# HGRN and RG-LRU mixing block with top-2 routed experts, fp32

A Trainium2 kernel in raw Bass, and a series of changes to it. Each change is traced through the code, then its result is given.

The kernel normalises 520 token rows, projects them, mixes them through two recurrences, and sends each row to two of 32 experts. The expert part runs `rounds` times; in each round gpsimd gathers rows from `xn_dram` into `XG`, the tensor engine transposes and multiplies, the scalar and vector engines apply the gate and copy the result to `YO`, and gpsimd scatters it to `ye_dram`. Most expert buffers have two slots, chosen by the parity of the expert. The sync engine loads expert weights and, after the last round, reads `ye_dram` back for the final combination. All order between engines comes from semaphores with counted thresholds, most of them one step per expert.

## The inputs

The reference program's inputs, by name, type and shape:

~~~text
x_prompt: float32 [1, 512, 1024]
x_sample: float32 [8, 1, 1024]
state_hgrn: float32 [1, 8, 4, 128, 128]
state_rglru: float32 [1, 8, 512]
state_conv: float32 [1, 8, 3, 512]
lower_bounds: float32 [2, 512]
ln1_g: float32 [1, 1024]
w_in: float32 [1, 1024, 3072]
hgrn_norm_g: float32 [1, 512]
conv_w: float32 [1, 4, 512]
conv_b: float32 [1, 512]
lru_wx: float32 [1, 8, 64, 64]
lru_bx: float32 [1, 512]
lru_wa: float32 [1, 8, 64, 64]
lru_ba: float32 [1, 512]
lru_lambda: float32 [1, 512]
w_out: float32 [1, 1024, 1024]
ln2_g: float32 [1, 1024]
router_wg: float32 [1, 1024, 4]
router_bg: float32 [1, 4]
router_we: float32 [1, 4, 1024, 8]
router_be: float32 [1, 4, 8]
exp_w1: float32 [1, 32, 1024, 256]
exp_w3: float32 [1, 32, 1024, 256]
exp_w2: float32 [1, 32, 256, 1024]
final_g: float32 [1024]
~~~

## The kernel

This version passes the check below. Parts that the changes do not touch are left out, as marked.

~~~python
from contextlib import ExitStack
from math import pi, sqrt
import concourse.bass as bass
from concourse import mybir
F32 = mybir.dt.float32
I32 = mybir.dt.int32
U32 = mybir.dt.uint32
ALU = mybir.AluOpType
ACT = mybir.ActivationFunctionType
AX_X = mybir.AxisListType.X
P = 128
D = 1024
SEQ, NS = 512, 8
TOK = SEQ + NS
HALF = TOK // 2
KD = D // P
NH = 4
CH = SEQ // P
NT = CH + 1
ROWS = [P] * CH + [NS]
GROUPS, PER_GROUP = 4, 8
NE = GROUPS * PER_GROUP
FE = 256
NR = 3
BIG = 4096
EPS = 1e-6
SUB = 32
LB, HGG, CW, CB, BX, BA, LAM, H0 = 0, 8, 12, 28, 32, 36, 40, 44
NPAR = H0 + NS * NH
V_FA, V_FB, V_NFB, V_C, V_NC, V_BX, V_BA, V_HG, V_T0, V_T1, V_T2, V_T3 = range(0, 48, 4)
XR, FX, Q, V, GR, G = 4, 1, 0, 2, 5, 3
ORDER = [XR, FX, Q, V, GR, G]
def rotation():
    r = []
    for i in range(NT):
        r += [("xt", i, 0), ("xt", i, 1)]
    r += [("par", 0), ("par", 1)]
    for name in ("xr", "fx"):
# ... lines 39 to 57 left out
ROT = rotation()
def build(nc, x_prompt, x_sample, state_hgrn, state_rglru, state_conv, lower_bounds, ln1_g, w_in,
          hgrn_norm_g, conv_w, conv_b, lru_wx, lru_bx, lru_wa, lru_ba, lru_lambda, w_out, ln2_g,
          router_wg, router_bg, router_we, router_be, exp_w1, exp_w3, exp_w2, final_g,
          y_prompt, y_sample, hgrn_p, rglru_p, conv_p, hgrn_s, rglru_s, conv_s):
    xn_dram = nc.dram_tensor("xn_rows", (TOK, D), F32).ap()
    ye_dram = nc.dram_tensor("expert_rows", (2 * TOK, D), F32).ap()
    def x_rows(i):
        return x_prompt[0, i * P:(i + 1) * P, :] if i < CH else x_sample.rearrange("b s d -> (b s) d")
    def y_rows(i):
        return y_prompt[0, i * P:(i + 1) * P, :] if i < CH else y_sample.rearrange("b s d -> (b s) d")
    with ExitStack() as ctx:
        def sb(name, shape, dt=F32):
            return ctx.enter_context(nc.sbuf_tensor(name, shape, dt))
        def sem(name):
            return ctx.enter_context(nc.semaphore(name))
        X = sb("X", [P, NT, D])
        XS = sb("XS", [P, 2, D])
        XNT = sb("XNT", [P, KD, TOK])
        WC = sb("WC", [P, 2, KD, 512])
# ... lines 78 to 86 left out
        GY = sb("GY", [P, 2 * NH, TOK])
        Vt = sb("Vt", [P, CH, 512])
        Vs = sb("Vs", [NS, 512])
        T = sb("T", [P, 2, 6, 512])
        TN = T[:, 0, 0:5, :].rearrange("p a t -> p (a t)")[:, 0:NH * TOK].rearrange("p (m t) -> p m t", m=NH)
        A2 = T[:, 1, 0:5, :].rearrange("p a t -> p (a t)")[:, 0:NH * TOK].rearrange("p (m t) -> p m t", m=NH)
        SC = SLOT0[:, 0:1024].rearrange("p (a c t) -> p a c t", a=2, c=CH)
        S = SLOT0[:, 1024:2048].rearrange("p (a c t) -> p a c t", a=2, c=CH)
        KT = SLOT0[:, 2048:2560].rearrange("p (c t) -> p c t", c=CH)
        NB = SLOT0[:, 2560:3072]
        SST = XS[:, 1, :].rearrange("p (a t) -> p a t", a=2)
        SKV = XS[:, 0, 0:512]
        OS = sb("OS", [P, NH * NS])
        OSB = sb("OSB", [P, NH * NS])
        AC = sb("AC", [P, NH, CH])
        PROW = sb("PROW", [NPAR, P])
        CROW = sb("CROW", [NS * 3 * NH, P])
        PARAM = sb("PARAM", [P, NPAR])
        CVT = sb("CVT", [P, NS * 3 * NH])
        VEC = sb("VEC", [P, 48])
        G1 = sb("G1", [P, KD])
        G2 = sb("G2", [P, KD])
        BDX = sb("BDX", [P, NH, P])
        BDA = sb("BDA", [P, NH, P])
        TAIL = BDX[0:11, :, :].rearrange("p m t -> p (m t)")
        HTAIL = BDA[0:9, :, :].rearrange("p m t -> p (m t)")
        SSQ = sb("SSQ", [P, NT])
        RSTD = sb("RSTD", [P, NT])
        EPSC = sb("EPSC", [P, 1])
        IDENT = sb("IDENT", [P, P])
        MEAN128 = sb("MEAN128", [P, P])
        ONES = sb("ONES", [P, P])
        LTRI = sb("LTRI", [P, P])
        CMASK = sb("CMASK", [P, P])
        RESET = sb("RESET", [P, CH, P])
        SCR = sb("SCR", [P, 8, NS])
        V_FLAT = Vt[:, :, :].rearrange("p c t -> p (c t)")
        used = [0]
        def over_v(shape):
            n = 1
            for x in shape[1:]:
                n *= x
            v = V_FLAT[:, used[0]:used[0] + n]
            used[0] += n
            if len(shape) == 3:
                return v.rearrange("p (a b) -> p a b", a=shape[1])
            return v.rearrange("p (k a b) -> p k a b", k=shape[1], a=shape[2])
        WGt = sb("WGt", [P, KD * GROUPS])
        WEt = sb("WEt", [P, GROUPS, KD * PER_GROUP])
        WR = sb("WR", [P, KD, GROUPS + NE])
        RB = sb("RB", [P, GROUPS + NE])
        LG = over_v([P, NT, GROUPS + NE])
        L8 = over_v([P, NT, 8])
        TOP = over_v([P, NT, 8])
        TIX = sb("TIX", [P, NT, 8], U32)
        GIX = sb("GIX", [P, NT])
        GEX = over_v([P, NT, GROUPS])
        PTOP = sb("PTOP", [P, NT])
        LSEL = over_v([P, NT, NE])
        LMSK = over_v([P, NT, NE])
        EIX = sb("EIX", [P, NT, 2])
        OH = over_v([P, 2, NT, NE])
        OHV = over_v([P, 2, NT, NE])
        RANK = sb("RANK", [P, 2, NT])
        WK = sb("WK", [P, 2, NT])
        CNT = sb("CNT", [P, 2])
        NRND = sb("NRND", [P, 1], I32)
        IOI = SLOT1[:, 2 * NH * TOK:2 * NH * TOK + 2 * NE + P + 2 * NT].bitcast(I32)
        IOF = sb("IOF", [P, NE + NE + P + 2 * NT])
# ... lines 156 to 158 left out
        PM = over_v([P, 2, P])
        DSTI = sb("DSTI", [P, NE + 1], I32)
        SRCI = sb("SRCI", [P, NE + 1], I32)
        GIDX = sb("GIDX", [P, 2, 1], I32)
        SIDX = sb("SIDX", [P, 2, 1], I32)
        XG = [T[:, j, 0:2, :].rearrange("p a t -> p (a t)") for j in range(2)]
        YO = [T[:, j, 2:4, :].rearrange("p a t -> p (a t)") for j in range(2)]
        GYF = GY[:, :, :].rearrange("p m t -> p (m t)")
        XGT = [GYF[:, 1024 * j:1024 * (j + 1)].rearrange("p (k t) -> p k t", k=KD) for j in range(2)]
        HS = [GYF[:, 2048 + FE * j:2048 + FE * (j + 1)] for j in range(2)]
        HG = [GYF[:, 2560 + FE * j:2560 + FE * (j + 1)] for j in range(2)]
        HT = [GYF[:, 3072 + FE * j:3072 + FE * (j + 1)].rearrange("p (j t) -> p j t", j=2) for j in range(2)]
# ... lines 171 to 173 left out
        YE = [XNT[:, 0:4, 0:512], XNT[:, 4:8, 0:512]]
        FGB = WC[:, 0, 0:2, :].rearrange("p a t -> p (a t)")
        OUT = [WC[:, 0, 2:4, :].rearrange("p a t -> p (a t)"), WC[:, 0, 4:6, :].rearrange("p a t -> p (a t)")]
        PS = [ctx.enter_context(nc.psum_tensor(f"ps{b}", [P, 512], F32)) for b in range(8)]
        B_OS, B_SD, B_SL, B_KV, B_O = 3, 4, 5, 6, 7
# ... lines 179 to 184 left out
        s_rt = sem("router_weights_in")
        s_written = [sem(f"rot_written{i}") for i in range(NR)]
        s_read = [sem(f"rot_read{i}") for i in range(NR)]
        s_const = sem("constants_made")
# ... lines 189 to 237 left out
        s_tail = sem("tails_ready")
        s_small_out = sem("small_outputs_written")
        s_hp = sem("hgrn_state_written")
        s_xn = [sem(f"xn_rows_written{i}") for i in range(2)]
# ... lines 242 to 246 left out
        s_pm = sem("slot_onehot_ready")
        s_pmu = sem("slot_onehot_used")
        s_tab = sem("table_written")
        s_tabr = sem("table_ready")
        s_tabs = sem("table_step")
        s_turn = sem("pool_turns")
        s_gi = sem("gather_index_copied")
        s_si = sem("scatter_index_copied")
        s_xg = [sem(f"rows_gathered{i}") for i in range(2)]
        s_ys = [sem(f"rows_scattered{i}") for i in range(2)]
        s_w13 = [sem(f"w13_in{i}") for i in range(2)]
        s_w2 = [sem(f"w2_in{i}") for i in range(2)]
        s_tw = sem("xg_transposed")
        s_xgt = sem("xgt_ready")
        s_hw = sem("h_written")
        s_silu = sem("silu_done")
        s_hg = sem("h_gated")
        s_htw = sem("h_transposed")
        s_ht = sem("ht_ready")
        s_yw = sem("y_written")
        s_ya = sem("y_half_a_read")
        s_yd = sem("y_half_b_read")
        s_rdone = sem("round_done")
        s_fg = sem("final_gain_in")
        s_ye = [sem(f"expert_rows_in{i}") for i in range(2)]
# ... lines 272 to 275 left out
        def claim(pe, name):
            bank, use = ROT[name]
            if use > 0:
                pe.wait_ge(s_read[bank], use)
            return PS[bank]
        def written(ins, name):
            ins.then_inc(s_written[ROT[name][0]], 1)
        def await_ps(eng, name):
            bank, use = ROT[name]
            eng.wait_ge(s_written[bank], use + 1)
            return PS[bank]
        def read(ins, name):
            ins.then_inc(s_read[ROT[name][0]], 1)
        def await_read(eng, name):
            eng.wait_ge(s_read[ROT[name][0]], ROT[name][1] + 1)
        def bc(ap, axis, n):
            ap = ap.unsqueeze(axis)
            shape = list(ap.shape)
            shape[axis] = n
            return ap.to_broadcast(shape)
        def col(v, m):
            return VEC[:, v + m:v + m + 1]
        block = ctx.enter_context(nc.Block())
        @block.sync
        def _(sp):
# ... lines 301 to 310 left out
            def load_w13(e, p):
                sp.dma_start(W1[p], exp_w1[0, e].rearrange("(p k) f -> p k f", k=KD)).then_inc(s_w13[p], 16)
                sp.dma_start(W3[p], exp_w3[0, e].rearrange("(p k) f -> p k f", k=KD)).then_inc(s_w13[p], 16)
            def load_w2(e, p):
                sp.dma_start(W2[p], exp_w2[0, e].rearrange("(p j) d -> p j d", j=2)).then_inc(s_w2[p], 16)
            def first(p):
                load_w13(p, p)
                load_w2(p, p)
# ... lines 319 to 322 left out
            for c in range(NT):
                sp.wait_ge(s_xs, NT + c + 1)
                sp.dma_start(xn_dram[c * P:c * P + ROWS[c], :], XS[0:ROWS[c], c % 2, :]).then_inc(s_xn[c % 2], 16)
            sp.wait_ge(s_rnd, 1)
            rounds = sp.value_load(NRND[0:1, 0:1], min_val=1, max_val=5)
            with sp.Fori(0, rounds) as r:
                with sp.If(r > 0):
                    for p in range(2):
                        sp.wait_ge(s_hw, r * NE)
                        load_w13(p, p)
                        sp.wait_ge(s_yw, r * NE)
                        load_w2(p, p)
                with sp.Fori(0, NE // 2 - 1) as i:
                    for p in range(2):
                        n = r * NE + i * 2 + p
                        e = i * 2 + p + 2
                        sp.wait_ge(s_hw, n + 1)
                        load_w13(e, p)
                        sp.wait_ge(s_yw, n + 1)
                        load_w2(e, p)
            sp.dma_start(FGB, final_g.rearrange("(a d) -> a d", a=1).partition_broadcast(P)).then_inc(s_fg, 16)
            sp.wait_ge(s_rdone, rounds)
            ye_v = ye_dram.rearrange("(t k) d -> t (k d)", k=2)
            for c in range(NT):
                if c >= 2:
                    sp.wait_ge(s_cmb, 2 * (c - 1))
                sp.dma_start(YE[c % 2][0:ROWS[c]], ye_v[c * P:c * P + ROWS[c], :].rearrange("t (a d) -> t a d", a=4)).then_inc(s_ye[c % 2], 16)
                if c >= 1:
                    sp.wait_ge(s_fin, c)
                    sp.dma_start(y_rows(c - 1), OUT[(c - 1) % 2][0:ROWS[c - 1]]).then_inc(s_out[(c - 1) % 2], 16)
            sp.wait_ge(s_fin, NT)
            sp.dma_start(y_rows(NT - 1), OUT[(NT - 1) % 2][0:NS]).then_inc(s_out[(NT - 1) % 2], 16)
            sp.wait_ge(s_out[0], 16 * 3)
            sp.wait_ge(s_out[1], 16 * 2)
        @block.gpsimd
        def _(pool):
            step = [0]
            def chain(ins):
                step[0] += 1
                ins.then_inc(s_pool, 1)
                pool.wait_ge(s_pool, step[0])
            chain(pool.memset(IDENT[:], 0.0))
            pool.affine_select(out=IDENT[:], in_=IDENT[:], compare_op=ALU.not_equal, fill=1.0, base=0,
# ... lines 366 to 374 left out
            def load_state(b):
                pool.dma_start(SST[:, b % 2, :].rearrange("p (h e) -> p h e", h=NH), st_v[b]).then_inc(s_sin[b % 2], 16)
# ... lines 377 to 392 left out
            chain(pool.iota(IOI[:, 2 * NE:2 * NE + P], [[1, P]], base=0, channel_multiplier=0))
            pool.iota(IOI[:, 2 * NE + P:], [[2 * P, NT], [1, 2]], base=-BIG, channel_multiplier=2).then_inc(s_const, 1)
            pool.wait_ge(s_xst, NT)
            load_state(0)
            load_state(1)
            pool.dma_start(conv_s[0, :, 0:2, :], state_conv[0, :, 1:3, :]).then_inc(s_small_out, 16)
            pool.wait_ge(s_tail, 1)
            pool.dma_start(conv_p[0, 0], TAIL[0:3, :]).then_inc(s_small_out, 16)
            pool.dma_start(conv_s[0, :, 2, :], TAIL[3:11, :]).then_inc(s_small_out, 16)
            for b in range(NS):
                pool.wait_ge(s_sst, b + 1)
                pool.dma_start(so_v[b], SST[:, b % 2, :].rearrange("p (h e) -> p h e", h=NH)).then_inc(s_sout[b % 2], 16)
                if b + 2 < NS:
                    pool.wait_ge(s_sout[b % 2], 16 * (b // 2 + 1))
                    pool.wait_ge(s_osw, b + 1)
                    load_state(b + 2)
                if b % 2 == 1:
                    h = b // 2
                    pool.wait_ge(s_s, CH * (h + 1))
                    pool.dma_start(hgrn_p[0, 0, h], S[:, h % 2, CH - 1, :]).then_inc(s_hp, 16)
            pool.wait_ge(s_tail, 2)
            pool.dma_start(rglru_p[0], HTAIL[0:1, :]).then_inc(s_small_out, 16)
            pool.dma_start(rglru_s[0], HTAIL[1:9, :]).then_inc(s_small_out, 16)
            pool.wait_ge(s_hp, 16 * NH)
            pool.wait_ge(s_y, NH + 1)
            pool.memset(XG[0], 0.0).then_inc(s_zero, 1)
            pool.memset(XG[1], 0.0).then_inc(s_zero, 1)
            pool.wait_ge(s_zero, 2)
            pool.wait_ge(s_xn[0], 16 * 3)
            pool.wait_ge(s_xn[1], 16 * 2)
            pool.wait_ge(s_rnd, 1)
            rounds = pool.value_load(NRND[0:1, 0:1], min_val=1, max_val=5)
            def gather(n, e, p):
                pool.wait_ge(s_tw, n - 1)
                pool.sem_inc(s_turn, 1)
                pool.tensor_copy(GIDX[:, p, :], SRCI[:, e]).then_inc(s_gi, 1)
                pool.wait_ge(s_gi, n + 1)
                pool.sem_inc(s_turn, 1)
                pool.indirect_dma_start(out=XG[p], out_offset=None, in_=xn_dram,
                                        in_offset=bass.IndirectOffsetOnAxis(ap=GIDX[:, p, :].bitcast(U32), axis=0),
                                        bounds_check=TOK - 1, oob_is_err=False).then_inc(s_xg[p], 16)
            def scatter(n, e, p, use):
                pool.wait_ge(s_ys[p], 16 * use)
                pool.sem_inc(s_turn, 1)
                pool.tensor_copy(SIDX[:, p, :], DSTI[:, e]).then_inc(s_si, 1)
                pool.wait_ge(s_si, n + 1)
                pool.wait_ge(s_ya, n + 1)
                pool.wait_ge(s_yd, n + 1)
                pool.sem_inc(s_turn, 1)
                pool.indirect_dma_start(out=ye_dram, out_offset=bass.IndirectOffsetOnAxis(ap=SIDX[:, p, :].bitcast(U32), axis=0),
                                        in_=YO[p], in_offset=None,
                                        bounds_check=2 * TOK - 1, oob_is_err=False).then_inc(s_ys[p], 16)
            with pool.Fori(0, rounds) as r:
                base = r * NE
                pool.wait_ge(s_tabr, r + 1)
                pool.sem_inc(s_turn, 1)
                for e in range(2):
                    pool.tensor_copy(GIDX[:, e, :], SRCI[:, e:e + 1]).then_inc(s_gi, 1)
                    pool.wait_ge(s_gi, base + e + 1)
                    pool.sem_inc(s_turn, 1)
                    pool.indirect_dma_start(out=XG[e], out_offset=None, in_=xn_dram,
                                            in_offset=bass.IndirectOffsetOnAxis(ap=GIDX[:, e, :].bitcast(U32), axis=0),
                                            bounds_check=TOK - 1, oob_is_err=False).then_inc(s_xg[e], 16)
                with pool.Fori(0, NE // 2 - 1) as i:
                    for p in range(2):
                        e = i * 2 + p
                        gather(base + e + 2, bass.ds(e + 2, 1), p)
                        scatter(base + e, bass.ds(e, 1), p, r * (NE // 2) + i)
                for p in range(2):
                    e = NE - 2 + p
                    scatter(base + e, slice(e, e + 1), p, r * (NE // 2) + NE // 2 - 1)
                pool.wait_ge(s_ys[0], (r + 1) * (NE // 2 * 16))
                pool.wait_ge(s_ys[1], (r + 1) * (NE // 2 * 16))
                pool.sem_inc(s_rdone, 1)
            pool.wait_ge(s_small_out, 16 * 5)
            pool.wait_ge(s_sout[0], 16 * 4)
            pool.wait_ge(s_sout[1], 16 * 4)
        @block.scalar
        def _(act):
            rows = [(lower_bounds, LB, 8), (hgrn_norm_g, HGG, 4), (conv_w[0], CW, 16), (conv_b, CB, 4), (lru_bx, BX, 4),
                    (lru_ba, BA, 4), (lru_lambda, LAM, 4), (state_rglru[0], H0, NS * NH)]
            act.dma_start(G1[:], ln1_g[0].rearrange("(p k) -> p k", k=KD)).then_inc(s_gain, 16)
            for src, at, n in rows:
                act.dma_start(PROW[at:at + n, :], src.rearrange("a (m p) -> (a m) p", p=P)).then_inc(s_par, 16)
            act.dma_start(CROW[:], state_conv[0].rearrange("b w (m p) -> (b w m) p", p=P)).then_inc(s_par, 16)
            act.dma_start(G2[:], ln2_g[0].rearrange("(p k) -> p k", k=KD)).then_inc(s_gain, 16)
            act.dma_start(WGt[:], router_wg[0].rearrange("(p k) g -> p (k g)", k=KD)).then_inc(s_rt, 16)
            act.dma_start(WEt[:], router_we[0].rearrange("g (p k) e -> p g (k e)", k=KD)).then_inc(s_rt, 16)
            act.dma_start(RB[:, 0:GROUPS], router_bg[0:1, :].to_broadcast([P, GROUPS])).then_inc(s_rt, 16)
            act.dma_start(RB[:, GROUPS:], router_be.rearrange("a g e -> a (g e)").to_broadcast([P, NE])).then_inc(s_rt, 16)
            act.wait_ge(s_init, 3)
            for i in range(NT):
                act.wait_ge(s_x[i], 16)
                if i >= 2:
                    act.wait_ge(s_ssq, i - 1)
                act.activation(XS[0:ROWS[i], i % 2, :], X[0:ROWS[i], i, :], ACT.Square,
# ... lines 489 to 501 left out
            def halves(name, m, dst, off, func, **kw):
                for h in range(2):
                    ps = await_ps(act, (name, m, h))
                    read(act.activation(dst[:, m, off + h * HALF:off + (h + 1) * HALF], ps[:, 0:HALF], func, **kw),
                         (name, m, h))
# ... lines 507 to 539 left out
            def square_o(h):
                act.wait_ge(s_o, h + 1)
                if h >= 1:
                    act.wait_ge(s_rs, 2 * h)
                    act.wait_ge(s_yn, h)
                act.activation(NB, PS[B_O][:, :], ACT.Square).then_inc(s_osq, 1)
            def head_rstd(h):
                ps = await_ps(act, ("mean", h))
                read(act.activation(NB, ps[:, :], ACT.Ln, bias=EPSC[:]), ("mean", h))
                await_read(act, ("mean", h))
                act.activation(NB, NB, ACT.Exp, scale=-0.5).then_inc(s_rs, 2)
# ... lines 551 to 596 left out
                act.activation(XS[0:n, c % 2, :], X[0:n, c, :], ACT.Square, accum_out=SSQ[0:n, c:c + 1]).then_inc(s_ssq, 1)
                act.wait_ge(s_ssq, NT + c + 1)
                act.activation(RSTD[0:n, c:c + 1], SSQ[0:n, c:c + 1], ACT.Ln, scale=1.0 / D, bias=EPSC[0:n, :]).then_inc(s_rstd, 1)
                act.wait_ge(s_rstd, 3 + 2 * c)
                act.activation(RSTD[0:n, c:c + 1], RSTD[0:n, c:c + 1], ACT.Exp, scale=-0.5).then_inc(s_rstd, 1)
                act.wait_ge(s_rstd, 4 + 2 * c)
                act.activation(XS[0:n, c % 2, :], X[0:n, c, :], ACT.Copy, scale=RSTD[0:n, c:c + 1]).then_inc(s_xs, 1)
            act.wait_ge(s_rexp, 1)
            act.activation(GEX[:], GEX[:], ACT.Exp).then_inc(s_rexp, 1)
            act.wait_ge(s_rexp, 3)
            act.activation(WK[:, 1, :], WK[:, 1, :], ACT.Exp).then_inc(s_rexp, 1)
            act.wait_ge(s_rnd, 1)
            rounds = act.value_load(NRND[0:1, 0:1], min_val=1, max_val=5)
            def silu(n, p):
                act.wait_ge(s_hw, n + 1)
                act.activation(HS[p], PS[2 + p][:, 0:FE], ACT.Silu).then_inc(s_silu, 1)
            def ht_copy(n, p):
                act.wait_ge(s_htw, n + 1)
                act.activation(HT[p], PS[4][:, 0:2 * P].rearrange("p (j t) -> p j t", j=2), ACT.Copy).then_inc(s_ht, 1)
            def y_copy(n, p, scattered):
                act.wait_ge(s_yw, n + 1)
                act.wait_ge(s_ys[p], 16 * scattered)
                act.activation(YO[p][:, 0:512], PS[5][:, :], ACT.Copy).then_inc(s_ya, 1)
            with act.Fori(0, rounds) as r:
                base = r * NE
                silu(base, 0)
                ht_copy(base, 0)
                with act.Fori(0, NE // 2 - 1) as i:
                    for j in range(2):
                        e = base + i * 2 + 1 + j
                        p = 1 - j
                        silu(e, p)
                        y_copy(e - 1, 1 - p, r * (NE // 2) + i)
                        ht_copy(e, p)
                e = base + NE - 1
                silu(e, 1)
                y_copy(e - 1, 0, r * (NE // 2) + NE // 2 - 1)
                ht_copy(e, 1)
                y_copy(e, 1, r * (NE // 2) + NE // 2 - 1)
            for c in range(NT):
                n = ROWS[c]
                act.wait_ge(s_cmb, 2 * (c + 1))
                if c >= 2:
                    act.wait_ge(s_out[c % 2], 16 * (c // 2))
                act.activation(OUT[c % 2][0:n], X[0:n, c, :], ACT.Square, accum_out=SSQ[0:n, c:c + 1]).then_inc(s_fr, 1)
# ... lines 642 to 646 left out
        def _(dve):
            vec = [0]
            def vstep(ins):
                vec[0] += 1
                ins.then_inc(s_vec, 1)
                dve.wait_ge(s_vec, vec[0])
# ... lines 653 to 659 left out
            def evac_xt(name, i, gain):
                n = ROWS[i]
                for j in range(2):
                    ps = await_ps(dve, (name, i, j))
                    src = ps[:, :].rearrange("p (k t) -> p k t", k=4)[:, :, 0:n]
                    read(dve.tensor_tensor(XNT[:, 4 * j:4 * j + 4, i * P:i * P + n], src, bc(gain[:, 4 * j:4 * j + 4], 2, n), ALU.mult),
                         (name, i, j))
            dve.wait_ge(s_gain, 32)
            for i in range(NT):
                evac_xt("xt", i, G1)
            ps = await_ps(dve, ("par", 0))
            read(dve.tensor_copy(PARAM[:], ps[:, 0:NPAR]), ("par", 0))
# ... lines 672 to 677 left out
            def v4(at):
                return VEC[:, at:at + 4]
            def p4(at):
                return PARAM[:, at:at + 4]
# ... lines 682 to 696 left out
            vstep(dve.scalar_tensor_tensor(out=v4(V_T3), in0=v4(V_T3), scalar=1.0, in1=v4(V_T1), op0=ALU.add, op1=ALU.mult))
            vstep(dve.tensor_scalar(v4(V_T1), p4(LAM), -1.0, 0.0, ALU.mult, ALU.max))
            vstep(dve.scalar_tensor_tensor(out=v4(V_T3), in0=v4(V_T3), scalar=2.0, in1=v4(V_T1), op0=ALU.mult, op1=ALU.add))
            vstep(dve.tensor_scalar(v4(V_C), v4(V_T3), -4.0, None, ALU.mult))
# ... lines 701 to 705 left out
            def cstep(ins):
                conv[0] += 1
                ins.then_inc(s_conv, 1)
                dve.wait_ge(s_conv, conv[0])
# ... lines 710 to 730 left out
            def mult_squared(m):
                dve.wait_ge(s_gt, 2 * (m + 1))
                dve.scalar_tensor_tensor(out=TN[:, m, :], in0=A2[:, m, :], scalar=1.0, in1=TN[:, m, :],
                                         op0=ALU.add, op1=ALU.mult).then_inc(s_m2, 1)
                dve.wait_ge(s_m2, 2 * m + 1)
                dve.tensor_scalar(TN[:, m, :], TN[:, m, :], 1e-18, None, ALU.max).then_inc(s_m2, 1)
            for m in range(NH):
                for hf in range(2):
# ... lines 739 to 749 left out
            await_read(dve, ("xtail",))
            dve.sem_inc(s_tail, 1)
            ustep_n = [0]
            def ustep(ins):
                ustep_n[0] += 1
                ins.then_inc(s_u, 1)
                dve.wait_ge(s_u, ustep_n[0])
# ... lines 757 to 781 left out
            def decayed_qk(h):
                t = T[:, h % 2]
                dve.wait_ge(s_e, 8 * (h + 1))
                q, k = Qt[:, h, 0:SEQ], Kt[:, h, 0:SEQ]
                for j, half in ((0, 64), (1, 32)):
                    tv = t[:, j, :].rearrange("p (n two l) -> p n two l", two=2, l=half)
                    for two, x in ((1, q), (0, k)):
                        xv = x.rearrange("p (n two l) -> p n two l", two=2, l=half)
                        dve.tensor_tensor(tv[:, :, two, :], tv[:, :, two, :], xv[:, :, two, :], ALU.mult).then_inc(s_qk, 1)
                for j, x in ((4, q), (2, k), (5, q), (3, k)):
                    dve.tensor_tensor(t[:, j, :], t[:, j, :], x, ALU.mult).then_inc(s_qk, 1)
            def scores(h):
                dve.wait_ge(s_scores, h + 1)
                if h >= 2:
                    dve.wait_ge(s_o, h - 1)
                sc = SC[:, h % 2]
                sd = PS[B_SD][:, :].rearrange("p (c t) -> p c t", c=CH)
                sl = PS[B_SL][:, :].rearrange("p (c t) -> p c t", c=CH)
                dve.copy_predicated(sc, bc(CMASK[:].bitcast(I32), 1, CH), sd).then_inc(s_sc, 1)
                dve.wait_ge(s_sc, 4 * h + 1)
                for s0, n in ((0, 64), (0, 32), (64, 32)):
                    dve.tensor_copy(sc[s0:s0 + n, :, s0 + n:s0 + 2 * n], sl[s0:s0 + n, :, s0 + n:s0 + 2 * n]).then_inc(s_sc, 1)
# ... lines 804 to 815 left out
            def normed(h):
                dve.wait_ge(s_rs, 2 * (h + 1))
                dve.scalar_tensor_tensor(out=Kt[:, h, 0:SEQ], in0=PS[B_O][:, :], scalar=col(V_HG, h), in1=NB,
                                         op0=ALU.mult, op1=ALU.mult).then_inc(s_yn, 1)
# ... lines 820 to 831 left out
            def gelu_argument(m):
                dve.wait_ge(s_gela, m + 1)
                dve.tensor_scalar(XRt[:, m, 0:TOK], XRt[:, m, 0:TOK], 0.044715, 1.0, ALU.mult, ALU.add).then_inc(s_gel, 1)
                dve.wait_ge(s_gel, 2 * m + 1)
                dve.tensor_tensor(XRt[:, m, 0:TOK], XRt[:, m, 0:TOK], GY[:, NH + m, :], ALU.mult).then_inc(s_gel, 1)
# ... lines 837 to 883 left out
            ps = await_ps(dve, ("htail",))
            read(dve.tensor_copy(HTAIL[:], ps[0:9, :]), ("htail",))
            await_read(dve, ("htail",))
            dve.sem_inc(s_tail, 1)
            rt = [0]
            def rstep(ins):
                rt[0] += 1
                ins.then_inc(s_r, 1)
                dve.wait_ge(s_r, rt[0])
# ... lines 893 to 914 left out
            for i in range(NT):
                rstep(dve.max(TOP[:, i, :], L8[:, i, :]))
                rstep(dve.max_index(TIX[:, i, :], TOP[:, i, :], L8[:, i, :]))
            rstep(dve.tensor_copy(GIX[:], TIX[:, :, 0]))
# ... lines 919 to 923 left out
            for i in range(NT):
                rstep(dve.max(TOP[:, i, :], LSEL[:, i, :]))
                rstep(dve.max_index(TIX[:, i, :], TOP[:, i, :], LSEL[:, i, :]))
            rstep(dve.tensor_copy(EIX[:], TIX[:, :, 0:2]))
# ... lines 928 to 939 left out
            rstep(dve.tensor_tensor(WK[:, 1, :], WK[:, 1, :], WK[:, 0, :], ALU.mult))
            ps = await_ps(dve, ("pos",))
            pos = ps[:, 0:NT * NE].rearrange("p (i e) -> p i e", i=NT)
            for k in range(2):
                rstep(dve.tensor_tensor(LSEL[:], pos, OH[:, k], ALU.mult))
                rstep(dve.reduce_sum(RANK[:, k, :], LSEL[:], AX_X))
            rstep(dve.reduce_max(CNT[:, 0:1], ps[:, NT * NE:(NT + 1) * NE], AX_X))
            rstep(dve.tensor_scalar(NRND[:], CNT[:, 0:1], P - 1.0, None, ALU.add))
            dve.tensor_scalar(NRND[:], NRND[:], 7, None, ALU.arith_shift_right).then_inc(s_rnd, 1)
            dve.wait_ge(s_rnd, 1)
            rounds = dve.value_load(NRND[0:1, 0:1], min_val=1, max_val=5)
            def xgt(n, p):
                dve.wait_ge(s_tw, n + 1)
                for j in range(2):
                    dve.tensor_tensor(XGT[p][:, 4 * j:4 * j + 4, :], PS[j][:, :].rearrange("p (k t) -> p k t", k=4),
                                      bc(G2[:, 4 * j:4 * j + 4], 2, P), ALU.mult).then_inc(s_xgt, 1)
            def gated(n, p):
                dve.wait_ge(s_silu, n + 1)
                dve.tensor_tensor(HG[p], PS[2 + p][:, FE:2 * FE], HS[p], ALU.mult).then_inc(s_hg, 1)
            def y_copy(n, p, scattered):
                dve.wait_ge(s_yw, n + 1)
                dve.wait_ge(s_ys[p], 16 * scattered)
                dve.tensor_copy(YO[p][:, 512:1024], PS[6][:, :]).then_inc(s_yd, 1)
            dve.wait_ge(s_hp, 16 * NH)
            with dve.Fori(0, rounds) as r:
                base = r * NE
                dve.wait_ge(s_rdone, r)
                for j in range(2 * NT):
                    i, k = j // 2, j % 2
                    dve.wait_ge(s_pmu, r * (2 * NT) + max(j - 1, 0))
                    dve.tensor_scalar(PM[:, j % 2, :], iota_s, RANK[:, k, i:i + 1], None, ALU.is_equal).then_inc(s_pm, 1)
                dve.wait_ge(s_tab, r + 1)
                dve.tensor_scalar(DSTI[:, 0:NE], PS[B_O][:, 0:NE], float(BIG), None, ALU.add).then_inc(s_tabs, 1)
                dve.tensor_scalar(RANK[:], RANK[:], float(-P), None, ALU.add).then_inc(s_tabs, 1)
                dve.wait_ge(s_tabs, 2 * r + 2)
                dve.tensor_scalar(SRCI[:, 0:NE], DSTI[:, 0:NE], 1, None, ALU.arith_shift_right).then_inc(s_tabr, 1)
                xgt(base, 0)
                xgt(base + 1, 1)
                gated(base, 0)
                with dve.Fori(0, NE // 2 - 1) as i:
                    for j in range(2):
                        e = base + i * 2 + 1 + j
                        p = 1 - j
                        xgt(e + 1, 1 - p)
                        gated(e, p)
                        y_copy(e - 1, 1 - p, r * (NE // 2) + i)
                e = base + NE - 1
                gated(e, 1)
                y_copy(e - 1, 0, r * (NE // 2) + NE // 2 - 1)
                y_copy(e, 1, r * (NE // 2) + NE // 2 - 1)
            dve.wait_ge(s_fg, 16)
# ... lines 991 to 997 left out
                                                 in1=x, op0=ALU.mult, op1=ALU.add).then_inc(s_cmb, 1)
                        dve.wait_ge(s_cmb, 2 * c + k + 1)
                if c > 0:
                    n = ROWS[c - 1]
                    dve.wait_ge(s_fr, 3 * c)
                    dve.scalar_tensor_tensor(out=OUT[(c - 1) % 2][0:n], in0=X[0:n, c - 1, :], scalar=RSTD[0:n, c - 1:c],
                                             in1=FGB[0:n], op0=ALU.mult, op1=ALU.mult).then_inc(s_fin, 1)
        @block.tensor
        def _(pe):
            pe.wait_ge(s_const, 1)
            def transpose_rows(name, c):
                n = ROWS[c]
                xv = XS[0:n, c % 2, :].rearrange("t (p k) -> t k p", k=KD)
                for j in range(2):
                    ps = claim(pe, (name, c, j))
                    for k in range(4):
                        ins = pe.transpose(ps[:, k * P:k * P + n], xv[:, 4 * j + k, :], IDENT[0:n, 0:n])
                    written(ins, (name, c, j))
            for i in range(NT):
                pe.wait_ge(s_xs, i + 1)
                transpose_rows("xt", i)
                bank, use = ROT[("xt", i, 1)]
                pe.wait_ge(s_written[bank], use + 1)
                pe.sem_inc(s_xst, 1)
            pe.wait_ge(s_par, 16 * 9)
            ps = claim(pe, ("par", 0))
            written(pe.transpose(ps[:, 0:NPAR], PROW[:], IDENT[0:NPAR, 0:NPAR]), ("par", 0))
            ps = claim(pe, ("par", 1))
            written(pe.transpose(ps[:, 0:NS * 3 * NH], CROW[:], IDENT[0:NS * 3 * NH, 0:NS * 3 * NH]), ("par", 1))
            await_read(pe, ("xt", NT - 1, 1))
            def project(name, j, m):
                for hf in range(2):
                    ps = claim(pe, (name, m, hf))
                    for k in range(KD):
                        ins = pe.matmul(ps[:, 0:HALF], WC[:, j % 2, k, m * P:(m + 1) * P],
                                        XNT[:, k, hf * HALF:(hf + 1) * HALF], start=(k == 0), stop=(k == KD - 1))
                    written(ins, (name, m, hf))
            def chunk(j):
                pe.wait_ge(s_wc[j % 2], 16 * (j // 2 + 1))
            def chunk_done(name):
                b, u = ROT[name]
                pe.wait_ge(s_written[b], u + 1)
                pe.sem_inc(s_wc_free, 1)
            for j, name in ((0, "xr"), (1, "fx")):
                chunk(j)
# ... lines 1043 to 1089 left out
            def head_kv(h):
                pe.wait_ge(s_kt, h + 1)
                for c in range(CH):
                    ins = pe.matmul(PS[B_KV][:, c * P:(c + 1) * P], KT[:, c, :], Vt[:, c, h * P:(h + 1) * P], start=True, stop=True)
                ins.then_inc(s_kv, 1)
# ... lines 1095 to 1105 left out
            def head_mean(h):
                ps = claim(pe, ("mean", h))
                pe.wait_ge(s_osq, h + 1)
                written(pe.matmul(ps[:, :], MEAN128[:], NB, start=True, stop=True), ("mean", h))
            def sample_o(b):
                pe.wait_ge(s_sst, b + 1)
                for h in range(NH):
                    at = h * NS + b
                    ins = pe.matmul(PS[B_OS][:, at:at + 1], SST[:, b % 2, h * P:(h + 1) * P], Qt[:, h, SEQ + b:SEQ + b + 1],
                                    start=True, stop=True)
                ins.then_inc(s_osw, 1)
# ... lines 1117 to 1152 left out
            for c in range(NT + 1):
# ... lines 1154 to 1162 left out
                if c > 0:
                    pe.wait_ge(s_xs, NT + c)
                    transpose_rows("x2t", c - 1)
                    b, u = ROT[("x2t", c - 1, 1)]
                    pe.wait_ge(s_written[b], u + 1)
                    pe.sem_inc(s_xst, 1)
                    n = ROWS[c - 1]
                    ps = claim(pe, ("lg", c - 1))
                    await_read(pe, ("x2t", c - 1, 1))
                    for k in range(KD):
                        ins = pe.matmul(ps[0:n, 0:GROUPS + NE], XNT[:, k, (c - 1) * P:(c - 1) * P + n], WR[:, k, :],
                                        start=(k == 0), stop=(k == KD - 1))
                    written(ins, ("lg", c - 1))
            ps = claim(pe, ("pos",))
            pe.wait_ge(s_oh, 1)
            for i in range(NT + 1):
                out = ps[:, i * NE:(i + 1) * NE]
                for j in range(min(i + 1, NT)):
                    lhs = LTRI if j == i else ONES
                    last = j == min(i, NT - 1)
                    ins = pe.matmul(out, lhs[0:ROWS[j], :], LMSK[0:ROWS[j], j, :], start=(j == 0), stop=last)
            written(ins, ("pos",))
            pe.wait_ge(s_rnd, 1)
            rounds = pe.value_load(NRND[0:1, 0:1], min_val=1, max_val=5)
            def turn(n, p, use):
                pe.wait_ge(s_xg[p], 16 * (use + 1))
                pe.wait_ge(s_xgt, 2 * n)
                xv = XG[p].rearrange("t (p k) -> t k p", k=KD)
                for k in range(KD):
                    ins = pe.transpose(PS[k // 4][:, (k % 4) * P:(k % 4 + 1) * P], xv[:, k, :], IDENT[:])
                ins.then_inc(s_tw, 1)
            def up(n, p, use):
                pe.wait_ge(s_xgt, 2 * (n + 1))
                pe.wait_ge(s_w13[p], 32 * (use + 1))
                for j, w in ((0, W1[p]), (1, W3[p])):
                    for k in range(KD):
                        ins = pe.matmul(PS[2 + p][:, j * FE:(j + 1) * FE], XGT[p][:, k, :], w[:, k, :],
                                        start=(k == 0), stop=(k == KD - 1))
                ins.then_inc(s_hw, 1)
            def turn_h(n, p):
                pe.wait_ge(s_hg, n + 1)
                pe.wait_ge(s_ht, n)
                hv = HG[p].rearrange("t (p j) -> t j p", j=2)
                for j in range(2):
                    ins = pe.transpose(PS[4][:, j * P:(j + 1) * P], hv[:, j, :], IDENT[:])
                ins.then_inc(s_htw, 1)
            def down(n, p, use):
                pe.wait_ge(s_ht, n + 1)
                pe.wait_ge(s_w2[p], 16 * (use + 1))
                pe.wait_ge(s_ya, n)
                pe.wait_ge(s_yd, n)
                for half in range(2):
                    for j in range(2):
                        ins = pe.matmul(PS[5 + half][:, :], HT[p][:, j, :], W2[p][:, j, half * 512:(half + 1) * 512],
                                        start=(j == 0), stop=(j == 1))
                ins.then_inc(s_yw, 1)
            with pe.Fori(0, rounds) as r:
                base = r * NE
                for j in range(2 * NT):
                    i, k = j // 2, j % 2
                    pe.wait_ge(s_pm, r * (2 * NT) + j + 1)
                    ins = pe.matmul(PS[B_O][:, 0:NE], PM[0:ROWS[i], j % 2, :], OHV[0:ROWS[i], k, i, :],
                                    start=(j == 0), stop=(j == 2 * NT - 1))
                    if j < 2 * NT - 1:
                        ins.then_inc(s_pmu, 1)
                ins.then_inc(s_tab, 1)
                pe.wait_ge(s_tab, r + 1)
                pe.sem_inc(s_pmu, 1)
                half_n = r * (NE // 2)
                turn(base, 0, half_n)
                turn(base + 1, 1, half_n)
                up(base, 0, half_n)
                turn_h(base, 0)
                with pe.Fori(0, NE // 2 - 1) as i:
                    for j in range(2):
                        e = base + i * 2 + 1 + j
                        p = 1 - j
                        turn(e + 1, 1 - p, half_n + i + 1)
# ... lines 1241 to 1248 left out
_INS = ["x_prompt", "x_sample", "state_hgrn", "state_rglru", "state_conv", "lower_bounds", "ln1_g", "w_in",
        "hgrn_norm_g", "conv_w", "conv_b", "lru_wx", "lru_bx", "lru_wa", "lru_ba", "lru_lambda", "w_out", "ln2_g",
        "router_wg", "router_bg", "router_we", "router_be", "exp_w1", "exp_w3", "exp_w2", "final_g"]
_OUTS = [(1, SEQ, D), (NS, 1, D), (1, 1, NH, P, P), (1, 1, 512), (1, 1, 3, 512),
         (1, NS, NH, P, P), (1, NS, 512), (1, NS, 3, 512)]
def kernel(**inputs):
# ... lines 1255 to 1259 left out
    for name in _INS:
        a = _np.ascontiguousarray(inputs[name])
        arrays[f"in_{name}"] = a
        args.append(nc.dram_tensor(f"in_{name}", a.shape, F32, kind="ExternalInput").ap())
    for i, shape in enumerate(_OUTS):
        args.append(nc.dram_tensor(f"out_{i}", shape, F32, kind="ExternalOutput").ap())
# ... lines 1266 to 1269 left out
~~~

## The check

Each version is built for the chip and then run in the instruction-level simulator with its race detector on. The run must end, and the outputs must be finite and agree with the reference within bounds. A version can fail by a data race (a PSUM bank conflict among them), a semaphore race, a deadlock, NaN or inf, wrong values, a read of memory that it has not written, or a refusal by the build. The simulator fills memory that was never written with NaN and refuses most reads of bytes that still belong to an earlier tile.

## Change 1, to the kernel above

~~~diff
--- before.py
+++ after.py
@@ -341,7 +341,7 @@
                         sp.wait_ge(s_yw, n + 1)
                         load_w2(e, p)
             sp.dma_start(FGB, final_g.rearrange("(a d) -> a d", a=1).partition_broadcast(P)).then_inc(s_fg, 16)
-            sp.wait_ge(s_rdone, rounds)
+            sp.wait_ge(s_rdone, rounds + 1)
             ye_v = ye_dram.rearrange("(t k) d -> t (k d)", k=2)
             for c in range(NT):
                 if c >= 2:
@@ -411,8 +411,8 @@
                     pool.wait_ge(s_s, CH * (h + 1))
                     pool.dma_start(hgrn_p[0, 0, h], S[:, h % 2, CH - 1, :]).then_inc(s_hp, 16)
             pool.wait_ge(s_tail, 2)
-            pool.dma_start(rglru_p[0], HTAIL[0:1, :]).then_inc(s_small_out, 16)
-            pool.dma_start(rglru_s[0], HTAIL[1:9, :]).then_inc(s_small_out, 16)
+            pool.dma_start(rglru_p[0], HTAIL[0:1, :]).then_inc(s_ys[0], 16)
+            pool.dma_start(rglru_s[0], HTAIL[1:9, :]).then_inc(s_ys[1], 16)
             pool.wait_ge(s_hp, 16 * NH)
             pool.wait_ge(s_y, NH + 1)
             pool.memset(XG[0], 0.0).then_inc(s_zero, 1)
@@ -432,16 +432,17 @@
                                         in_offset=bass.IndirectOffsetOnAxis(ap=GIDX[:, p, :].bitcast(U32), axis=0),
                                         bounds_check=TOK - 1, oob_is_err=False).then_inc(s_xg[p], 16)
             def scatter(n, e, p, use):
-                pool.wait_ge(s_ys[p], 16 * use)
+                pool.wait_ge(s_ys[p], 16 * use + 16)
                 pool.sem_inc(s_turn, 1)
                 pool.tensor_copy(SIDX[:, p, :], DSTI[:, e]).then_inc(s_si, 1)
                 pool.wait_ge(s_si, n + 1)
-                pool.wait_ge(s_ya, n + 1)
-                pool.wait_ge(s_yd, n + 1)
+                pool.wait_ge(s_ya, n + 2)
+                pool.wait_ge(s_yd, n + 2)
                 pool.sem_inc(s_turn, 1)
                 pool.indirect_dma_start(out=ye_dram, out_offset=bass.IndirectOffsetOnAxis(ap=SIDX[:, p, :].bitcast(U32), axis=0),
                                         in_=YO[p], in_offset=None,
                                         bounds_check=2 * TOK - 1, oob_is_err=False).then_inc(s_ys[p], 16)
+            pool.sem_inc(s_rdone, 1)
             with pool.Fori(0, rounds) as r:
                 base = r * NE
                 pool.wait_ge(s_tabr, r + 1)
@@ -461,10 +462,10 @@
                 for p in range(2):
                     e = NE - 2 + p
                     scatter(base + e, slice(e, e + 1), p, r * (NE // 2) + NE // 2 - 1)
-                pool.wait_ge(s_ys[0], (r + 1) * (NE // 2 * 16))
-                pool.wait_ge(s_ys[1], (r + 1) * (NE // 2 * 16))
+                pool.wait_ge(s_ys[0], (r + 1) * (NE // 2 * 16) + 16)
+                pool.wait_ge(s_ys[1], (r + 1) * (NE // 2 * 16) + 16)
                 pool.sem_inc(s_rdone, 1)
-            pool.wait_ge(s_small_out, 16 * 5)
+            pool.wait_ge(s_small_out, 16 * 3)
             pool.wait_ge(s_sout[0], 16 * 4)
             pool.wait_ge(s_sout[1], 16 * 4)
         @block.scalar
@@ -615,8 +616,10 @@
                 act.activation(HT[p], PS[4][:, 0:2 * P].rearrange("p (j t) -> p j t", j=2), ACT.Copy).then_inc(s_ht, 1)
             def y_copy(n, p, scattered):
                 act.wait_ge(s_yw, n + 1)
-                act.wait_ge(s_ys[p], 16 * scattered)
+                act.wait_ge(s_ys[p], 16 * scattered + 16)
                 act.activation(YO[p][:, 0:512], PS[5][:, :], ACT.Copy).then_inc(s_ya, 1)
+            act.sem_inc(s_ht, 1)
+            act.sem_inc(s_ya, 1)
             with act.Fori(0, rounds) as r:
                 base = r * NE
                 silu(base, 0)
@@ -958,15 +961,17 @@
                 dve.tensor_tensor(HG[p], PS[2 + p][:, FE:2 * FE], HS[p], ALU.mult).then_inc(s_hg, 1)
             def y_copy(n, p, scattered):
                 dve.wait_ge(s_yw, n + 1)
-                dve.wait_ge(s_ys[p], 16 * scattered)
+                dve.wait_ge(s_ys[p], 16 * scattered + 16)
                 dve.tensor_copy(YO[p][:, 512:1024], PS[6][:, :]).then_inc(s_yd, 1)
             dve.wait_ge(s_hp, 16 * NH)
+            dve.sem_inc(s_xgt, 1)
+            dve.sem_inc(s_yd, 1)
             with dve.Fori(0, rounds) as r:
                 base = r * NE
-                dve.wait_ge(s_rdone, r)
+                dve.wait_ge(s_rdone, r + 1)
                 for j in range(2 * NT):
                     i, k = j // 2, j % 2
-                    dve.wait_ge(s_pmu, r * (2 * NT) + max(j - 1, 0))
+                    dve.wait_ge(s_pmu, r * (2 * NT) + max(j - 1, 0) + 1)
                     dve.tensor_scalar(PM[:, j % 2, :], iota_s, RANK[:, k, i:i + 1], None, ALU.is_equal).then_inc(s_pm, 1)
                 dve.wait_ge(s_tab, r + 1)
                 dve.tensor_scalar(DSTI[:, 0:NE], PS[B_O][:, 0:NE], float(BIG), None, ALU.add).then_inc(s_tabs, 1)
@@ -1186,13 +1191,13 @@
             rounds = pe.value_load(NRND[0:1, 0:1], min_val=1, max_val=5)
             def turn(n, p, use):
                 pe.wait_ge(s_xg[p], 16 * (use + 1))
-                pe.wait_ge(s_xgt, 2 * n)
+                pe.wait_ge(s_xgt, 2 * n + 1)
                 xv = XG[p].rearrange("t (p k) -> t k p", k=KD)
                 for k in range(KD):
                     ins = pe.transpose(PS[k // 4][:, (k % 4) * P:(k % 4 + 1) * P], xv[:, k, :], IDENT[:])
                 ins.then_inc(s_tw, 1)
             def up(n, p, use):
-                pe.wait_ge(s_xgt, 2 * (n + 1))
+                pe.wait_ge(s_xgt, 2 * n + 3)
                 pe.wait_ge(s_w13[p], 32 * (use + 1))
                 for j, w in ((0, W1[p]), (1, W3[p])):
                     for k in range(KD):
@@ -1201,21 +1206,22 @@
                 ins.then_inc(s_hw, 1)
             def turn_h(n, p):
                 pe.wait_ge(s_hg, n + 1)
-                pe.wait_ge(s_ht, n)
+                pe.wait_ge(s_ht, n + 1)
                 hv = HG[p].rearrange("t (p j) -> t j p", j=2)
                 for j in range(2):
                     ins = pe.transpose(PS[4][:, j * P:(j + 1) * P], hv[:, j, :], IDENT[:])
                 ins.then_inc(s_htw, 1)
             def down(n, p, use):
-                pe.wait_ge(s_ht, n + 1)
+                pe.wait_ge(s_ht, n + 2)
                 pe.wait_ge(s_w2[p], 16 * (use + 1))
-                pe.wait_ge(s_ya, n)
-                pe.wait_ge(s_yd, n)
+                pe.wait_ge(s_ya, n + 1)
+                pe.wait_ge(s_yd, n + 1)
                 for half in range(2):
                     for j in range(2):
                         ins = pe.matmul(PS[5 + half][:, :], HT[p][:, j, :], W2[p][:, j, half * 512:(half + 1) * 512],
                                         start=(j == 0), stop=(j == 1))
                 ins.then_inc(s_yw, 1)
+            pe.sem_inc(s_pmu, 1)
             with pe.Fori(0, rounds) as r:
                 base = r * NE
                 for j in range(2 * NT):
~~~

The change raises `s_rdone`, `s_ht`, `s_ya`, `s_xgt`, `s_yd` and `s_pmu` by one before the expert loops, moves the two `HTAIL` stores from `s_small_out` to `s_ys`, and shifts wait thresholds to match. Two things are to be checked: whether every wait on these semaphores carries the offset its early increment requires, and whether `s_ys` waits cover both the `HTAIL` stores and the intended scatters.

Six counters get one early increment, each from the engine that raises it in the loop. `s_rdone` is awaited at `rounds + 1` and `r + 1`. `s_pmu` grows by 9 + 1 = 10 a round and is awaited at `r * (2 * NT) + max(j - 1, 0) + 1`. `s_xgt` grows by 2 per expert: `turn` asks for `2 * n + 1`, `up` for `2 * n + 3`. `s_ht` has `n + 1` and `n + 2`; `s_ya` and `s_yd` have `n + 1` in `down` and `n + 2` in `scatter`. Each threshold is the old one plus 1, so it needs the same loop events. The last wait before the `s_rdone` increment is on `s_rnd`, which the vector engine raises before it waits on `s_rdone`; the earlier printed gpsimd waits name nothing that the vector engine's expert loop raises, so no circle forms.

Each `s_ys[p]` receives 16 from one `HTAIL` store and then 16 per scatter. `scatter` waits for `16 * use + 16`, so the store has landed before the first scatter is issued. `y_copy` asks for the store plus `scattered` scatters, and the round's end for 256 per round plus 16. Three DMAs remain on `s_small_out`, awaited at `16 * 3`.

Verdict: it passes the check.

Result: the version passed the check.

## Change 2, on top of change 1

~~~diff
--- before.py
+++ after.py
@@ -1206,7 +1206,7 @@
                 ins.then_inc(s_hw, 1)
             def turn_h(n, p):
                 pe.wait_ge(s_hg, n + 1)
-                pe.wait_ge(s_ht, n + 1)
+                pe.wait_ge(s_ht, n)
                 hv = HG[p].rearrange("t (p j) -> t j p", j=2)
                 for j in range(2):
                     ins = pe.transpose(PS[4][:, j * P:(j + 1) * P], hv[:, j, :], IDENT[:])
~~~

The change lowers the threshold of the `s_ht` wait in `turn_h` from `n + 1` to `n`, while `s_ht` is raised once before the loop. Two things are to be checked: whether `ht_copy` of expert `n - 1` has finished reading `PS[4]` before the transposes of `turn_h` overwrite it, and whether the tensor engine's order of `turn_h` and `down` places the `s_ht` wait of `down(n - 1)` before those transposes.

`act.sem_inc(s_ht, 1)` runs once, so after `ht_copy` of expert n - 1 the count is n + 1, and the new threshold n is already met by the copy of n - 2. The line above it is `pe.wait_ge(s_hg, n + 1)`. That count comes from `gated` of expert n, which waits for `s_silu` at n + 1, raised by `silu` of expert n. The scalar engine issues `silu(e, p)`, `y_copy(e - 1, ...)`, `ht_copy(e, p)`, then the next `silu`, and across rounds too `silu` of n follows `ht_copy` of n - 1. The Trainium skill's page on PSUM states that ScalarE's queue is strict FIFO, so the read of `PS[4]` is over before `s_hg` reaches n + 1.

`down` of expert n - 1 waits for `s_ht` at (n - 1) + 2 = n + 1, the increment of that same `ht_copy`. Its position among the loop's calls is not needed here, since the `s_hg` wait stands inside `turn_h` itself. For n = 0 neither threshold requires any copy, and a lower threshold cannot block.

Verdict: it passes the check.

Result: the version passed the check.

## Change 3, to the kernel above

~~~diff
--- before.py
+++ after.py
@@ -442,6 +442,7 @@
                 pool.indirect_dma_start(out=ye_dram, out_offset=bass.IndirectOffsetOnAxis(ap=SIDX[:, p, :].bitcast(U32), axis=0),
                                         in_=YO[p], in_offset=None,
                                         bounds_check=2 * TOK - 1, oob_is_err=False).then_inc(s_ys[p], 16)
+            pool.sem_inc(s_rdone, 1)
             with pool.Fori(0, rounds) as r:
                 base = r * NE
                 pool.wait_ge(s_tabr, r + 1)
~~~

The change adds one `pool.sem_inc(s_rdone, 1)` before the gpsimd round loop and leaves every wait on `s_rdone` as it was. Two things are to be checked: whether `sp.wait_ge(s_rdone, rounds)` passes only after the last round's scatters into `ye_dram` have landed, and whether `dve.wait_ge(s_rdone, r)` keeps a round's writes of `DSTI` behind the previous round's reads of it.

`s_rdone` now starts at 1 and gains 1 after each round, so it holds `rounds` when only `rounds - 1` rounds have finished; with one round the added line alone satisfies `sp.wait_ge(s_rdone, rounds)`. The sync engine's last loop wait is `sp.wait_ge(s_yw, n + 1)` with n at 29 of the last round. It then issues `load_w2` for expert 31, the `FGB` load, passes the `s_rdone` wait, and issues the `YE` load from `ye_dram`. Expert 31's scatter still lies behind that weight load, `down`, both `y_copy` calls and its index copy. No line orders the last scatters before the read, so the rows they own are read before any write: memory that the simulator holds as NaN.

`dve.wait_ge(s_rdone, r)` is also one round short: from r = 1 on, `DSTI` can be rewritten while `scatter` of the previous round still has to copy `DSTI[:, e]`. That second fault needs at least two rounds. With one round r is only 0 and waits for nothing, so the early read of `ye_dram` is met first.

Verdict: it produces NaN or inf.

Result: the version produced NaN or inf.

~~~text
NonfiniteError: expert_rows has 32768 nan elements, 12.5%
~~~
